# A change to a kernel

A Trainium2 kernel in Tile. Each change is traced through the code before it is run; then its result is given, and at the end why.

## The inputs

From the reference program:

~~~python
D_MODEL = 1024
BATCH = 1
SEQ = 512
DEPTH = 2
CHUNK = 64
Q_BLOCK = 128
N_MIXERS = 2
ATTN_HEADS = 8
ATTN_HEAD_DIM = 64
ATTN_WIDTH = ATTN_HEADS * 2 * ATTN_HEAD_DIM
ROPE_DIM = ATTN_HEAD_DIM // 4
ROPE_THETA = 500000.0
CONV_WIDTH = 3
CONV_CH = D_MODEL
D_FF = -(-8 * D_MODEL // (3 * 256)) * 256
ALPHA = (2 * DEPTH) ** 0.25
BETA = (8 * DEPTH) ** -0.25
N_ATTN_LAYERS = (DEPTH + 1) // 2
N_CONV_LAYERS = DEPTH // 2
LN_EPS = 1e-5
NEG_INF = -1e30
DEPTH_2 = 1
N_HEADS_ATTN = 8
N_KV_HEADS = 2
HEAD_DIM_ATTN = 64
ATTN_GROUP = N_HEADS_ATTN // N_KV_HEADS
WINDOW = 128
ATTN_BLOCK = WINDOW
N_REL_BUCKETS = 32
REL_MAX_DISTANCE = 128
N_HEADS_MLSTM = 4
HEAD_DIM_MLSTM = 128
MLSTM_CHUNK = 64
CONV_WIDTH_2 = 5
ATTN_Q_W = N_HEADS_ATTN * HEAD_DIM_ATTN
ATTN_KV_W = N_KV_HEADS * HEAD_DIM_ATTN
MLSTM_W = N_HEADS_MLSTM * HEAD_DIM_MLSTM
MLSTM_GATE_W = 2 * 2 * N_HEADS_MLSTM
MERGE_W = 2 * D_MODEL
D_IN_PROJ = sum(IN_SPLITS)
N_GROUPS = 4
EXPERTS_PER_GROUP = 8
TOP_K_EXPERT = 2
def setup_inputs(seed=0):
    out = dict(first_inputs(seed))
    for name, value in second_inputs(seed + 1).items():
        if name != "x":
            out[name + "_2"] = value
    return out
def setup_inputs(seed=0):
    import zlib
    import numpy as np
    out = dict(_drawn_inputs(seed))
    spreads = {}
    factors = {'attn_lambda_q2': 5.712,
     'attn_subln_g': 2.909,
     'norm1_g_2': 3.376,
     'attn_q_gain_2': 6.664,
     'attn_k_gain_2': 7.375,
     'attn_sink_2': 8.0,
     'mlstm_conv_b_2': 18.733,
     'mlstm_out_gain_2': 4.933,
     'merge_b_2': 7.072,
     'norm2_g_2': 2.704,
     'b_router_group_2': 3.343,
     'b_router_expert_2': 3.149}
    for name, (base, spread) in spreads.items():
        noise = np.random.default_rng([zlib.crc32(name.encode()), seed]).standard_normal(out[name].shape)
        drawn = base * np.exp(spread * noise) if base else spread * noise
        out[name] = __import__('jax').numpy.asarray(drawn.astype(out[name].dtype))
    for name, factor in factors.items():
        out[name] = (out[name] * factor).astype(out[name].dtype)
    return out
~~~

## The kernel

This version passes the check below. Parts that the changes do not touch are left out, as marked.

~~~python
import math
from contextlib import ExitStack
from itertools import chain, islice
import concourse.bass as bass
import concourse.tile as tile
from concourse import mybir
from concourse._compat import with_exitstack
F32 = mybir.dt.float32
F32R = mybir.dt.float32r
BF16 = mybir.dt.bfloat16
I32 = mybir.dt.int32
U32 = mybir.dt.uint32
# ... lines 13 to 18 left out
P = 128
T = 512
NT = T // P
D = 1024
KD = D // P
# ... lines 24 to 33 left out
def blocks_kernel(ctx: ExitStack, tc: tile.TileContext, a, out):
# ... lines 35 to 41 left out
    psum = ctx.enter_context(tc.tile_pool(name="psum", bufs=4, space=PSUM))
# ... lines 43 to 45 left out
    ring = dense.enter_context(tc.tile_pool(name="ring", bufs=2))
    def pbank(tag, name="pb"):
        return psum.tile([P, T], F32, tag=tag, name=name)
    def split(hi, lo, src):
        act.activation(hi, src, AF.Copy)
        dve.tensor_tensor(out=lo, in0=src, in1=hi.bitcast(F32), op=ALU.subtract)
    class Weights:
        def __init__(self):
            self.plan, self.raw, self.parts, self.n = [], {}, {}, 0
        def add(self, src, kt, cols, gain=None):
            self.plan.append((src, kt, cols, gain))
        def load(self, i):
            if i < len(self.plan) and i not in self.raw:
                src, kt, cols, gain = self.plan[i]
                raw = ring.tile([P, kt, cols], F32, tag="raw", name="raw")
                if callable(src):
                    src(raw)
                else:
                    for k0, k1 in ((0, kt // 2), (kt // 2, kt)) if i == 0 else ((0, kt),):
                        nc.sync.dma_start(raw[:, k0:k1], src[k0 * P:k1 * P].rearrange("(k p) c -> p k c", p=P))
                if gain is not None:
                    nc.gpsimd.tensor_tensor(out=raw, in0=raw, in1=gain().unsqueeze(2).to_broadcast([P, kt, cols]),
                                            op=ALU.mult)
                self.raw[i] = raw
        def prepare(self, i):
            if i < len(self.plan) and i not in self.parts:
                self.load(i)
# ... lines 73 to 76 left out
                for k0, k1 in ((0, hk), (hk, kt))[:kt]:
                    split(hi[:, k0:k1], lo[:, k0:k1], self.raw[i][:, k0:k1])
                self.parts[i] = (hi, lo)
        def get(self):
            i = self.n
            self.n += 1
            self.prepare(i)
            self.load(i + 1)
            self.prepare(i + 1)
            self.load(i + 2)
            return self.parts.pop(i)
    W = Weights()
    def weave(*streams):
        live = [[0, n, g] for g, n in streams]
        while live:
            e = min(live, key=lambda e: e[0] / e[1])
            e[0] += 1
            if next(e[2], live) is live:
                live.remove(e)
    def run(gen):
        for _ in gen:
            pass
    def mm3(ps, ah, al, bh, bl, start, stop):
        pe.matmul(ps, al, bh, start=start, stop=False)
        pe.matmul(ps, ah, bl, start=False, stop=False)
        pe.matmul(ps, ah, bh, start=False, stop=stop)
# ... lines 103 to 129 left out
    def to_T_half(xt, src, t, g):
        ps = psum.tile([P, 4, P], F32, tag="m", name="tp")
        for j in range(4):
            pe.transpose(ps[:, j, :], src[:, j * P:(j + 1) * P], ident)
        split(xt[0][:, 4 * g:4 * g + 4, t * P:(t + 1) * P],
              xt[1][:, 4 * g:4 * g + 4, t * P:(t + 1) * P], ps)
    def to_T(xt, src, t):
        for g in range(2):
            to_T_half(xt, src[:, g * 512:(g + 1) * 512], t, g)
    VEC = {}
    vecs = const.tile([P, P], F32, tag="vecs", name="vecs")
    def load_vectors(pool):
# ... lines 142 to 154 left out
        act.activation(vecs, vps, AF.Copy)
# ... lines 156 to 160 left out
    def make_bias(pool):
# ... lines 162 to 166 left out
        ps = pbank("m", "bps")
        pe.matmul(ps[0:8], tab, oh, start=True, stop=True)
        sb = pool.tile([8, T], F32, tag="pr1", name="sb")
        act.activation(sb, ps[0:8], AF.Copy)
        nc.gpsimd.dma_start(bias_dram, sb)
    class Norm:
        def __init__(self, g, b):
            self.g = lnp.tile([P, D], F32, tag="g", name="g")
            self.b = lnp.tile([P, D], F32, tag="b", name="b")
            nc.gpsimd.dma_start(self.g, bcast_rows(g, D))
            nc.gpsimd.dma_start(self.b, bcast_rows(b, D))
            self.sums = small.tile([P, NT, 2], F32, tag="lns", name="lns", bufs=2)
        def residual(self, t, half, ps):
            sl = X[:, t, half * 512:(half + 1) * 512]
            dve.scalar_tensor_tensor(out=sl, in0=sl, scalar=ALPHA, in1=ps, op0=ALU.mult, op1=ALU.add,
                                     accum_out=self.sums[:, t, half:half + 1])
            self.scr = ps
        def tile(self, t):
            x, s = X[:, t, :], self.sums[:, t]
            nm = small.tile([P, 2], F32, tag="lnm", name="lnm")
            for i, c in enumerate((HALF_MEAN, 1.0)):
                dve.tensor_scalar(out=nm[:, i:i + 1], in0=s[:, 0:1], scalar1=s[:, 1:2], scalar2=-c / D,
                                  op0=ALU.add, op1=ALU.mult)
            ss = small.tile([P, 2], F32, tag="nss", name="nss")
            for hh in range(2):
                act.activation(self.scr, x[:, hh * 512:(hh + 1) * 512], AF.Square, scale=HALF_MEAN,
                               bias=nm[:, 0:1], accum_out=ss[:, hh:hh + 1])
            dve.scalar_tensor_tensor(out=x, in0=x, scalar=nm[:, 1:2], in1=self.g, op0=ALU.add, op1=ALU.mult)
            rs = rms_scale(ss, LN_EPS)
            dve.scalar_tensor_tensor(out=x, in0=x, scalar=rs, in1=self.b, op0=ALU.mult, op1=ALU.add)
    HALF_MEAN = (0.5 / D) ** 0.5
    def rms_half(t, hh, ss, scr):
        act.activation(scr, X[:, t, hh * 512:(hh + 1) * 512], AF.Square, scale=HALF_MEAN,
                       accum_out=ss[:, hh:hh + 1])
    def rms_scale(ss, eps):
        h = small.tile([P, 1], F32, tag="ns1", name="ns1")
        dve.tensor_scalar(out=h, in0=ss[:, 0:1], scalar1=ss[:, 1:2], scalar2=0.5 * eps,
                          op0=ALU.add, op1=ALU.add)
        rs = small.tile([P, 1], F32, tag="nrs", name="nrs")
        newton(rs, h, 1)
        return rs
    def out_parts(nk):
        parts = [(k, min(4, nk - k)) for k in range(0, nk, 4)]
        return parts, (parts if len(parts) == 2 else [parts[-1]] + parts[:-1])
    def plan_out(w, nk, first=None):
        for half, pp in enumerate(out_parts(nk)):
            for k0, kt in (first if half == 0 and first else pp):
                W.add(w[k0 * P:(k0 + kt) * P, half * 512:(half + 1) * 512], kt, 512)
    def out_half0(kh, kl, nk, fin, first=None):
        banks = [None] * NT
        seen = 0
        for k0, kt in first or out_parts(nk)[0]:
            wh, wl = W.get()
            for t in range(NT):
                if banks[t] is None:
                    banks[t] = pbank("g", "po")
                for k in range(kt):
                    mm3(banks[t], kh[:, k0 + k, t * P:(t + 1) * P], kl[:, k0 + k, t * P:(t + 1) * P],
                        wh[:, k, :], wl[:, k, :], seen + k == 0, seen + k == nk - 1)
                if seen + kt == nk:
                    fin(t, 0, banks[t])
                yield
            seen += kt
    def out_half1(kh, kl, nk, fin, done):
        pp = out_parts(nk)[1]
        banks = [None] * NT
        seen = 0
        for k0, kt in pp[:-2]:
            wh, wl = W.get()
            for t in range(NT):
                if banks[t] is None:
                    banks[t] = pbank("g", "po")
                for k in range(kt):
                    mm3(banks[t], kh[:, k0 + k, t * P:(t + 1) * P], kl[:, k0 + k, t * P:(t + 1) * P],
                        wh[:, k, :], wl[:, k, :], seen + k == 0, False)
                yield
            seen += kt
        ws = [(k0, kt) + W.get() for k0, kt in pp[-2:]]
        for t in range(NT):
            if banks[t] is None:
                banks[t] = pbank("g", "po")
            s = seen
            for k0, kt, wh, wl in ws:
                for k in range(kt):
                    mm3(banks[t], kh[:, k0 + k, t * P:(t + 1) * P], kl[:, k0 + k, t * P:(t + 1) * P],
                        wh[:, k, :], wl[:, k, :], s == 0, s == nk - 1)
                    s += 1
# ... lines 254 to 259 stand in the diff
            for evac, (wh, wl) in zip(evacs, ws):
                ps = psum.tile([P, 256], F32, tag="g", name="pq")
                for k in range(KD):
                    mm3(ps, xt[0][:, k, t * P:(t + 1) * P], xt[1][:, k, t * P:(t + 1) * P],
                        wh[:, k, :], wl[:, k, :], k == 0, k == KD - 1)
                evac(t, ps)
                yield
# ... lines 267 to 284 stand in the diff
        load_xt(t)
    with tc.tile_pool(name="att", bufs=2, side="right", reuse_waits="tile") as ap_, \
            tc.tile_pool(name="att1", bufs=1, side="right", reuse_waits="tile") as a1:
        V = a1.tile([P, NT, D], F32, tag="V", name="V")
        oT = (a1.tile([P, KD, T], F32R, tag="oh", name="oh"), a1.tile([P, KD, T], F32R, tag="ol", name="ol"))
        plan_out(a["attn_w_o"][0], KD, WO_FIRST)
        def rotary(x):
            v = x.rearrange("p t (c e) -> p t c e", e=64)
            x1, x2 = v[:, :, :, 0:8], v[:, :, :, 8:16]
            cc = rope[:, 0].unsqueeze(2).to_broadcast([P, NT, 4, 8])
            ss = rope[:, 1].unsqueeze(2).to_broadcast([P, NT, 4, 8])
            tmp = ap_.tile([P, 4, NT * 4, 8], F32, tag="pr1", name="rt")
            tmp = [tmp[:, i].rearrange("p (t c) e -> p t c e", c=4) for i in range(4)]
            for o, i0, i1 in ((0, x1, cc), (1, x2, ss), (2, x2, cc), (3, x1, ss)):
                dve.tensor_tensor(out=tmp[o], in0=i0, in1=i1, op=ALU.mult)
# ... lines 300 to 313 stand in the diff
                pe.transpose(ps[:, t * P:(t + 1) * P], qk[n, h // 2][:, t, h % 2 * P:(h % 2 + 1) * P], ident)
            return ps
        def head_start(h):
            kT = ap_.tile([P, 2, T], F32R, tag="kT", name="kT")
            qT = ap_.tile([P, 2, 2, T], F32R, tag="qT", name="qT")
            up, down = slice(0, 64), slice(64, P)
            ps = head_turned("k", h)
            for c, rows in enumerate((up, down)):
                split(kT[up, c], kT[down, c], ps[rows])
            ps = head_turned("q", h)
            for c, rows in enumerate((up, down)):
                split(qT[up, c, 0], qT[down, c, 0], ps[rows])
                split(qT[down, c, 1], qT[up, c, 1], ps[rows])
            return dict(kT=kT, qT=qT, o=ap_.tile([P, NT, P], F32, tag="o", name="o"),
                        ss=ap_.tile([P, NT], F32, tag="ss", name="ss"))
        def head_scores(u):
            t, qT, kT = u["t"], u["qT"], u["kT"]
            nk = (t + 1) * P
            mx = small.tile([P, 2], F32, tag="mx", name="mx")
            sm = small.tile([P, 2], F32, tag="sm", name="sm")
            S = []
            for c in range(2):
                s = pbank("m", "sc")
                for i in (1, 0):
                    pe.matmul(s[:, :nk], qT[:, c, i, t * P:(t + 1) * P], kT[:, c, :nk], start=i == 1, stop=i == 0)
                dve.memset(s[0:64, nk - 64:nk], NEG)
                dve.reduce_max(out=mx[:, c:c + 1], in_=s[:, :nk], axis=AX.X)
                S.append(s)
            dve.tensor_scalar(out=mx, in0=mx, scalar1=-0.125, scalar2=None, op0=ALU.mult)
            pr = [ap_.tile([P, T], F32, tag=f"pr{c}", name="pr") for c in range(2)]
            for c in range(2):
                act.activation(pr[c][:, :nk], S[c][:, :nk], AF.Exp, bias=mx[:, c:c + 1], scale=0.125,
                               accum_out=sm[:, c:c + 1])
            rc = small.tile([P, 2], F32, tag="rc", name="rc")
            dve.reciprocal(rc, sm)
            cf = small.tile([P, 1], F32, tag="cf", name="cf")
            dve.scalar_tensor_tensor(out=cf, in0=sm[:, 0:1], scalar=nlam, in1=rc[:, 1:2],
                                     op0=ALU.mult, op1=ALU.mult)
            dve.scalar_tensor_tensor(out=pr[0][:, :nk], in0=pr[1][:, :nk], scalar=cf,
                                     in1=pr[0][:, :nk], op0=ALU.mult, op1=ALU.add)
            u["pr"], u["rc"] = pr[0], rc
        def head_turn(u):
            pr, t = u["pr"], u["t"]
            nk = (t + 1) * P
            pt = pbank("m", "pta")
            for b in range(t + 1):
                pe.transpose(pt[:, b * P:(b + 1) * P], pr[:, b * P:(b + 1) * P], ident)
            u["aT"] = ap_.tile([P, T], F32, tag="aT", name="aT", bufs=1)
            act.activation(u["aT"][:, :nk], pt[:, :nk], AF.Copy)
        def head_values(u):
            h, t, rc, o, ss, aT = (u[n] for n in ("h", "t", "rc", "o", "ss", "aT"))
            po = pbank("m", "pov")
            for b in range(t + 1):
                pe.matmul(po[:, :P], aT[:, b * P:(b + 1) * P], V[:, b, h * P:(h + 1) * P],
                          start=b == 0, stop=b == t)
            act.activation(o[:, t, :], po[:, :P], AF.Copy, scale=rc[:, 0:1])
            act.activation(po[:, P:2 * P], po[:, :P], AF.Square, scale=rc[:, 0:1], accum_out=ss[:, t:t + 1])
        def head_norm(u, t0, t1):
            o, ss = u["o"], u["ss"]
            rs = small.tile([P, NT], F32, tag="rs4", name="rs4")
            rsqrt(rs[:, t0:t1], ss[:, t0:t1], t1 - t0, LN_EPS, 1.0 / P)
            for t in range(t0, t1):
                dve.tensor_scalar(out=o[:, t, :], in0=o[:, t, :], scalar1=rs[:, t:t + 1], scalar2=None,
                                  op0=ALU.mult)
        def head_out(u, t0, t1):
            h, o, sl = u["h"], u["o"], slice(t0 * P, t1 * P)
            pt = pbank("m", "pto")
            for t in range(t0, t1):
                pe.transpose(pt[:, t * P:(t + 1) * P], o[:, t, :], ident)
            act.activation(oT[0][:, h, sl], pt[:, sl], AF.Copy, scale=gsub)
            dve.scalar_tensor_tensor(out=oT[1][:, h, sl], in0=pt[:, sl], scalar=gsub,
                                     in1=oT[0][:, h, sl].bitcast(F32), op0=ALU.mult, op1=ALU.subtract)
        def attend():
            units = [dict(h=h, t=t) for h in range(8) for t in range(NT)]
            n = len(units)
            heads = {0: head_start(0)}
            ends = {i: (0, NT) for i in range(NT - 1, n - 1, NT)} | {n - 2: (0, NT - 1), n - 1: (NT - 1, NT)}
            for i in range(n + 2):
                if i < n:
                    u = units[i]
                    h = u["h"]
                    u.update(heads[h])
                    head_scores(u)
                    if u["t"] == 2 and h + 1 < 8:
                        heads[h + 1] = head_start(h + 1)
                    yield
                if i > 1:
                    head_values(units[i - 2])
                    if i - 2 in ends:
                        head_norm(units[i - 2], *ends[i - 2])
                    yield
                if 0 < i <= n:
                    head_turn(units[i - 1])
                    yield
                if i - 3 in ends:
                    head_out(units[i - 3], *ends[i - 3])
            yield
            head_out(units[n - 1], *ends[n - 1])
        norm0 = Norm(a["ln1_g"][0], a["ln1_b"][0])
        gsub = a1.tile([P, 1], F32, tag="gsub", name="gsub")
        nc.sync.dma_start(gsub, a["attn_subln_g"].rearrange("a b -> b a"))
        rope = a1.tile([P, 2, NT, 8], F32, tag="rope", name="rope")
        nc.sync.dma_start(rope, a["c_rope"].rearrange("(t p) c e -> p c t e", p=P))
# ... lines 417 to 429 stand in the diff
        lam2 = a1.tile([P, 2], F32, tag="lam2", name="lam2")
        dve.reduce_sum(out=lam2, in_=lp, axis=AX.X)
        act.activation(lam2, lam2, AF.Exp)
        nlam = a1.tile([P, 1], F32, tag="nlam", name="nlam")
# ... lines 434 to 444 stand in the diff
        run(att)
        run(fill)
        xt = new_xt()
        def done0(t, xt=xt):
            norm0.tile(t)
            to_T(xt, X[:, t, :], t)
        run(out_half1(oT[0], oT[1], KD, norm0.residual, done0))
    def plan_cols(w, c0, n=256, gain=None):
        W.add(w[:, c0:c0 + n], KD, n, gain)
    def proj_T(xt, evac, nk=KD):
        wh, wl = W.get()
        for f in range(2):
            ps = pbank("g", "pT")
            for k in range(nk):
                mm3(ps, wh[:, k, f * P:(f + 1) * P], wl[:, k, f * P:(f + 1) * P],
                    xt[0][:, k], xt[1][:, k], k == 0, k == nk - 1)
            evac(f, ps)
            yield
    def proj_T_first(xt, *evacs):
        ws = [W.get() for _ in evacs]
        ps = [[pbank("g", "pT") for _ in range(2)] for _ in evacs]
        for h0, h1 in ((0, 256), (256, 512)):
            for c, (wh, wl) in enumerate(ws):
                for f in range(2):
                    for k in range(KD):
                        mm3(ps[c][f][:, h0:h1], wh[:, k, f * P:(f + 1) * P], wl[:, k, f * P:(f + 1) * P],
                            xt[0][:, k, h0:h1], xt[1][:, k, h0:h1], k == 0, k == KD - 1)
                    if h1 == 512:
                        evacs[c](f, ps[c][f])
    def plan_ffn(l):
        for c in range(KF // 2):
            plan_cols(a["ffn_w_gate"][l], 256 * c)
            plan_cols(a["ffn_w_up"][l], 256 * c)
        plan_out(a["ffn_w_down"][l], KF)
    def swiglu(l, xt, norm, done, prep=None):
        with tc.tile_pool(name="ffn", bufs=1, side="right", reuse_waits="tile") as fp, \
                tc.tile_pool(name="ffw", bufs=2, side="right", reuse_waits="tile") as fw:
            hh = fp.tile([P, KF, T], F32R, tag="hh", name="hh")
            hl = fp.tile([P, KF, T], F32R, tag="hl", name="hl")
            for c in range(KF // 2):
                sg = [fw.tile([P, T], F32, tag=f"sg{f}", name="sg", bufs=1) for f in range(2)]
                def gate(f, ps):
                    act.activation(sg[f], ps, AF.Silu)
                def up(f, ps):
                    dve.tensor_tensor(out=sg[f], in0=sg[f], in1=ps, op=ALU.mult)
                    split(hh[:, 2 * c + f, :], hl[:, 2 * c + f, :], sg[f])
                if c == 0:
                    proj_T_first(xt, gate, up)
                else:
                    run(proj_T(xt, gate))
                    run(proj_T(xt, up))
            if prep is not None:
                prep(fw)
            run(out_half0(hh, hl, KF, norm.residual))
            run(out_half1(hh, hl, KF, norm.residual, done))
    plan_ffn(0)
    norm1 = Norm(a["ln2_g"][0], a["ln2_b"][0])
    xn = new_xt()
    def done1(t, xt=xn):
        norm1.tile(t)
        to_T(xt, X[:, t, :], t)
    for c in range(4):
        for g in (1, 2, 0):
            plan_cols(a["conv_w_in"][0], 1024 * g + 256 * c)
    plan_out(a["conv_w_out"][0], KD)
    swiglu(0, xt, norm1, done1)
    xt = xn
    with tc.tile_pool(name="cnv", bufs=1, side="right", reuse_waits="tile") as cp, \
            tc.tile_pool(name="cnw", bufs=2, side="right", reuse_waits="tile") as cw:
        yT = (cp.tile([P, KD, T], F32R, tag="yh", name="yh"), cp.tile([P, KD, T], F32R, tag="yl", name="yl"))
        u = [cp.tile([P, T + 2], F32, tag=f"u{i}", name="u") for i in range(4)]
        for i in range(4):
            dve.memset(u[i][:, 0:2], 0.0)
        for c in range(4):
            cg = [cw.tile([P, T], F32, tag=f"cg{f}", name="cg") for f in range(2)]
            yy = [cw.tile([P, T], F32, tag=f"yy{f}", name="yy") for f in range(2)]
            def cgate(f, ps):
                act.activation(cg[f], ps, AF.Copy)
            def conv(f, ps):
                ch, uu, y = 2 * c + f, u[2 * (c % 2) + f], yy[f]
# ... lines 525 to 533 left out
            if c == 0:
                proj_T_first(xt, cgate, conv)
            else:
                run(proj_T(xt, cgate))
                run(proj_T(xt, conv))
            run(proj_T(xt, bgate))
        plan_ffn(1)
        norm2 = Norm(a["ln1_g"][1], a["ln1_b"][1])
        xt = new_xt()
        def done2(t, xt=xt):
            norm2.tile(t)
            to_T(xt, X[:, t, :], t)
        run(out_half0(yT[0], yT[1], KD, norm2.residual))
        run(out_half1(yT[0], yT[1], KD, norm2.residual, done2))
# ... lines 548 to 552 left out
    def done3(t, xt=h1):
# ... lines 554 to 560 left out
        for hh in range(2):
            y = pool.tile([P, 512], F32, tag=f"sg{hh}", name="h1", bufs=1)
            cs = slice(hh * 512, (hh + 1) * 512)
            act.activation(y, X[:, t, cs], AF.Copy, scale=rs)
            to_T_half(xt, y, t, hh)
    GATE_ROWS = ((0, 0), (32, 8), (64, 4), (96, 12))
    def gate_weights(dst):
        raw = ml.tile([P, KD, 16], F32, tag="gmr", name="gmr")
        nc.gpsimd.dma_start(raw, a["w_in_2"][0][:, 2816:2832].rearrange("(k p) c -> p k c", p=P))
        nc.gpsimd.memset(dst, 0.0)
        for col, src in GATE_ROWS:
            dve.tensor_copy(dst[:, :, col:col + 4], raw[:, :, src:src + 4])
    def plan_block2():
# ... lines 574 to 582 left out
        W.add(gate_weights, KD, P, norm1_gain)
        for c in range(2):
            cols(2304 + 256 * c)
        for i, wb in enumerate((a["w_branch_attn_2"][0], a["w_branch_mlstm_2"][0])):
            for c in range(4):
                cols(2832 + 1024 * i + 256 * c)
                W.add(wb[:, 256 * c:256 * c + 256], 4, 256)
# ... lines 590 to 594 left out
    swiglu(1, xt, norm3, done3, prep3)
    lnx.close()
    left = ctx.enter_context(ExitStack())
    ml = left.enter_context(tc.tile_pool(name="ml", bufs=1, side="right", reuse_waits="tile"))
# ... lines 599 to 611 left out
    for i, key in enumerate(("attn_q_gain_2", "attn_k_gain_2")):
# ... lines 613 to 636 left out
    def proj_attn():
        yield from proj_tm(h1, *[lambda t, ps, c=c: act.activation(qa[:, t, 256 * c:256 * c + 256], ps, AF.Copy)
                                 for c in range(2)])
        yield from proj_tm(h1, lambda t, ps: act.activation(kv[:, t, :], ps, AF.Copy))
# ... lines 641 to 647 left out
    def proj_qk_m():
        for c in range(4):
            def conv5(f, ps):
                ch = 2 * c + f
                x = cw_[f]
                act.activation(x[:, 2:T + 2], ps, AF.Copy)
# ... lines 654 to 662 left out
            yield from proj_T(h1, conv5)
    def proj_v_m():
        for c in range(2):
            yield from proj_tm(h1, lambda t, ps: act.activation(
                va_[:, t, 2 * c:2 * c + 2, 0:P], ps.rearrange("p (h e) -> p h e", e=P), AF.Copy))
    def proj_gates():
# ... lines 669 to 674 left out
        gh, gl = W.get()
        ps = pbank("g", "pgm")
        for k in range(KD):
            mm3(ps, gh[:, k], gl[:, k], h1[0][:, k, :], h1[1][:, k, :], k == 0, k == KD - 1)
        act.activation(grow, ps, AF.Identity, bias=gb_)
        yield
    def window_attn():
        up, down = slice(0, 64), slice(64, P)
        def turn(x):
            ps = pbank("m", "wt")
# ... lines 685 to 687 left out
        def parts(dst, rows_hi, rows_lo, ps, rows, i):
            gain = wgain[rows, i:i + 1]
            act.activation(dst[rows_hi], ps[rows], AF.Copy, scale=gain)
            dve.scalar_tensor_tensor(out=dst[rows_lo], in0=ps[rows], scalar=gain, in1=dst[rows_hi].bitcast(F32),
                                     op0=ALU.mult, op1=ALU.subtract)
        ps = turn(kv[:, :, 0:P])
        for g, rows in enumerate((up, down)):
            parts(kT[:, g, 0], up, down, ps, rows, 1)
            parts(kT[:, g, 1], down, up, ps, rows, 1)
        yield
        def queries(i):
            ps = turn(qa[:, :, i * P:(i + 1) * P])
            qT = w2.tile([P, 2, T], F32R, tag="qT", name="qT")
            for j, rows in enumerate((up, down)):
# ... lines 702 to 704 left out
        yield
        units = [dict(t=t, g=i // 2, i=i) for i in range(4) for t in range(NT)]
        for n in range(len(units) + 1):
            if n < len(units):
# ... lines 709 to 713 left out
                yield
            if n > 0:
                yield from window_values(units[n - 1])
    def window_scores(u):
# ... lines 718 to 722 left out
        for j in range(2):
            s = pbank("m", "ws")
# ... lines 725 to 742 left out
    def window_values(u):
# ... lines 744 to 746 left out
        for j in range(2):
            pt = pbank("m", "wpt")
# ... lines 749 to 751 left out
            act.activation(p_[:, :nb * P], pt[:, :nb * P], AF.Copy)
            pT.append(p_)
        yield
# ... lines 755 to 762 left out
        yield
    def branch_T(y, scales=None):
        for i in range(4):
            ps = pbank("m", "btp")
            for t in range(NT):
                pe.transpose(ps[:, t * P:(t + 1) * P], y[:, t, i * P:(i + 1) * P], ident)
            if scales is None:
                split(yT[0][:, i, :], yT[1][:, i, :], ps)
            else:
                act.activation(yT[0][:, i, :], ps, AF.Copy, scale=scales(i))
                dve.scalar_tensor_tensor(out=yT[1][:, i, :], in0=ps, scalar=scales(i),
                                         in1=yT[0][:, i, :].bitcast(F32), op0=ALU.mult, op1=ALU.subtract)
            yield
    run(proj_attn())
# ... lines 777 to 779 left out
    def gemms():
        yield from proj_qk_m()
        yield from proj_v_m()
        yield from proj_gates()
    weave((gemms(), 17), (window_attn(), 50))
    def proj_o():
        for c in range(2):
# ... lines 787 to 791 left out
            yield from proj_tm(h1, gate)
# ... lines 793 to 805 left out
    def gate_rows():
# ... lines 807 to 816 left out
        act.activation(lf, l[64:128], AF.Copy)
# ... lines 818 to 824 left out
        yield
# ... lines 826 to 849 left out
        yield
# ... lines 851 to 858 left out
        for n, (lo, hi) in enumerate(PAIRS):
# ... lines 860 to 862 left out
        yield
        ps = psum.tile([P, 2, NT, 64], F32, tag="m", name="gps")
# ... lines 865 to 867 left out
        act.activation(acol[:, 0:4, :], ps[:, 0], AF.Copy)
        act.activation(floor, ps[:, 1], AF.Exp, scale=-1.0)
        ps = psum.tile([P, 6, 64], F32, tag="m", name="gps2")
        for n in range(6):
            pe.transpose(ps[:, n, :], R[:, n, :], ident[:64, :64])
        act.activation(acol[:, 4:10, :], ps, AF.Copy)
        gp.close()
        yield
    def mlstm_head(h):
# ... lines 877 to 888 left out
        yield
        prev = None
        for i in range(NT + 1):
            if i < NT:
# ... lines 893 to 914 left out
                yield
            if prev is not None:
# ... lines 917 to 927 left out
                act.activation(hh[:, n, :], ov[:, 0, 0:P], AF.Copy, scale=den[:, 0:1])
# ... lines 929 to 932 left out
                yield
# ... lines 934 to 940 left out
        yield
    run(gate_rows())
# ... lines 943 to 946 left out
    def merge(i, out_cb):
        for c in range(4):
# ... lines 949 to 951 left out
            yield from proj_T(h1, gate)
            yield from proj_T(yT, lambda f, ps: out_cb(2 * c + f, tg[f], ps), nk=4)
    def merge_a(d, g, ps):
        dve.scalar_tensor_tensor(out=ua[:, d, :], in0=g, scalar=1.0, in1=ps, op0=ALU.add, op1=ALU.mult)
    def mlstm():
        for h in range(4):
            yield from mlstm_head(h)
    weave((merge(0, merge_a), 16), (mlstm(), 40))
    run(branch_T(om, lambda i: vec("mlstm_out_gain_2", i)))
# ... lines 961 to 969 left out
    run(merge(1, merge_m))
# ... lines 971 to 977 left out
    SLOTS = 64
# ... lines 979 to 981 left out
    RING = [("pcs", "piece")] * 6 + [("ring", t) for t in ("raw", "raw", "whi", "whi", "wlo", "wlo")] \
# ... lines 983 to 1046 left out
    def turn_half(t, hh):
        xT[t, hh] = r2.tile([P, 4, P], F32, tag="xT", name="xT", bufs=3)
        ps = psum.tile([P, 4, P], F32, tag="m", name="rtp")
        for j in range(4):
            pe.transpose(ps[:, j, :], X[:, t, (4 * hh + j) * P:(4 * hh + j + 1) * P], ident)
        act.activation(xT[t, hh], ps, AF.Copy)
# ... lines 1053 to 1081 left out
    GRP = 4
# ... lines 1083 to 1093 left out
    first = []
    def place(t):
# ... lines 1096 to 1100 left out
        if t == 0:
            first.extend(psum.tile([P, 2, GRP * SLOTS], F32, tag="g", name="fst") for _ in range(4))
        oh = groups[0][0]
        for d in range(KD):
            for part, h in enumerate((h2l, h2h)):
                pe.matmul(first[d // 2][:, d % 2], h[:, t, d * P:(d + 1) * P], oh[:, t],
                          start=t + part + d % 2 == 0, stop=t == NT - 1 and part == 1 and d % 2 == 1)
# ... lines 1108 to 1111 left out
    run(out_half0(uT[0], uT[1], KD, fin2))
    wo2 = [W.get() for _ in range(2)]
    for t in range(NT):
        ps = pbank("m", "po")
        for i, (wh, wl) in enumerate(wo2):
            for k in range(4):
                kk = 4 * i + k
                mm3(ps, uT[0][:, kk, t * P:(t + 1) * P], uT[1][:, kk, t * P:(t + 1) * P],
                    wh[:, k, :], wl[:, k, :], kk == 0, kk == KD - 1)
# ... lines 1121 to 1138 left out
    for i, ps in enumerate(first):
        act.activation(groups[0][1][:, 2 * i:2 * i + 2, :], ps, AF.Copy)
# ... lines 1141 to 1163 left out
    for i, s_ in enumerate((s1, s2)):
# ... lines 1165 to 1170 left out
    act.activation(tw3[:, :, :, 0], tok.unsqueeze(2).to_broadcast([P, NT, E_]), AF.Copy)
    act.activation(tw[:, :, 3 * E_:], tok.unsqueeze(2), AF.Copy)
# ... lines 1173 to 1179 left out
    def gather(oh, xg, n, d0, d1):
        per = T // n
        for d in range(d0, d1, per):
            ps = psum.tile([P, per, n], F32, tag="m", name="gat")
            for i in range(per):
                cs = slice((d + i) * P, (d + i + 1) * P)
                for t in range(NT):
                    for part, h in enumerate((h2l, h2h)):
                        pe.matmul(ps[:, i, :], h[:, t, cs], oh[:, t], start=t == 0 and part == 0,
                                  stop=t == NT - 1 and part == 1)
            act.activation(xg[:, d:d + per, :], ps, AF.Copy)
    LOW, HIGH = slice(0, 64), slice(64, 128)
    def slot_rows(n, oh, wt, idx, w):
        ps = psum.tile([SLOTS, n, 4], F32, tag="m", name="sr")
# ... lines 1194 to 1198 left out
        act.activation(w, ps[:, :, 1], AF.Copy)
# ... lines 1200 to 1208 left out
    def hidden(xs, pc_, w, s=None):
        gu = pbank("g", "gu")
# ... lines 1211 to 1214 left out
        s = x2.tile([SLOTS, T], F32, tag="s", name="s") if s is None else s
# ... lines 1216 to 1220 left out
    def turned(s):
        ps = psum.tile([P, 4, SLOTS], F32, tag="m", name="htp")
# ... lines 1223 to 1225 left out
        act.activation(hT, ps, AF.Copy)
        return hT
    def down(hT, pc_, idx):
        y = pbank("g", "y")
        for f in range(4):
            st = dict(start=f == 0, stop=f == 3)
            for c, rows in enumerate((LOW, HIGH)):
                pe.matmul(y[rows], hT[:, f, :], pc_[4 + f // 2][:, f % 2, c * 512:(c + 1) * 512], **st)
        yt = scr[LOW, next(turn) % 2, :]
        for c, rows in enumerate((LOW, HIGH)):
            act.activation(yt[:, c * 512:(c + 1) * 512], y[rows], AF.Copy)
# ... lines 1237 to 1245 left out
    def late_hidden(oh, wt, pc_):
        xr = scr[LOW, 2, :]
        for c in range(2):
            ps = pbank("m", "lg")
            for t in range(NT):
                for part, h in enumerate((h2l, h2h)):
                    pe.matmul(ps[LOW], oh[:, t], h[:, t, c * 512:(c + 1) * 512],
                              start=t == 0 and part == 0, stop=t == NT - 1 and part == 1)
            act.activation(xr[:, c * 512:(c + 1) * 512], ps[LOW], AF.Copy)
        slot_rows(1, lambda t, r: oh[:, t], wt, late_i, late_w)
        xg = scr[:, 3, 0:T].rearrange("p (k n) -> p k n", n=SLOTS)
        ps = psum.tile([P, KD, SLOTS], F32, tag="m", name="ltp")
        for k in range(KD):
            pe.transpose(ps[:, k, :], xr[:, k * P:(k + 1) * P], ident[:64, :64])
        act.activation(xg, ps, AF.Copy)
# ... lines 1261 to 1351 left out
def kernel(**inputs):
    import numpy as np
    import concourse.bacc as bacc
    from concourse.bass_utils import run_bass_kernel_spmd
# ... lines 1356 to 1364 left out
~~~

## The check

Each version is built for the chip and then run in the instruction-level simulator with its race detector on. The run must end, and the outputs must be finite and agree with the reference within bounds. A version can fail by a data race, a semaphore race, a deadlock, NaN or inf, wrong values, a read of memory that it has not written, or a refusal by the build. The simulator fills memory that was never written with NaN and refuses most reads of bytes that still belong to an earlier tile. Tile gives a tile its slot at its first write; tiles of one tag take their slots in the order in which the code first writes them, while other ready work may be reordered; a deadlock over slots is found when the kernel is built.

## Change 1, to the kernel above

~~~diff
--- before.py
+++ after.py
@@ -254,6 +254,25 @@
             fin(t, 1, banks[t])
             done(t)
             yield
+    def plan_wide(w):
+        for k0 in (0, 4):
+            W.add(w[k0 * P:(k0 + 4) * P], 4, 512)
+    def proj_wide(xt, evac):
+        banks = [None] * NT
+        def part(t, j, w):
+            if banks[t] is None:
+                banks[t] = pbank("g", "pq")
+            for k in range(4):
+                kk = 4 * j + k
+                mm3(banks[t], xt[0][:, kk, t * P:(t + 1) * P], xt[1][:, kk, t * P:(t + 1) * P],
+                    w[0][:, k, :], w[1][:, k, :], kk == 0, kk == KD - 1)
+            if j == 1:
+                evac(t, banks[t])
+        for j in range(2):
+            w = W.get()
+            for t in range(NT):
+                part(t, j, w)
+                yield
     def proj_tm(xt, *evacs):
         ws = [W.get() for _ in evacs]
         for t in range(NT):
@@ -267,18 +286,23 @@
     xt = new_xt()
     wq = a["attn_w_qkv"][0]
     def plan_v(c):
-        W.add(wq[:, 2048 + 256 * c:2304 + 256 * c], KD, 256)
+        plan_wide(wq[:, 2048 + 512 * c:2560 + 512 * c])
     def plan_qk(c):
-        W.add(wq[:, 256 * c:256 * c + 256], KD, 256)
-        W.add(wq[:, 1024 + 256 * c:1280 + 256 * c], KD, 256)
-    ATT_WEAVE = ((12, 21), (12, 24), (10, 21), (2, 9), (4, 9), (4, 12), (7, 2))
+        for k0 in (0, 4):
+            def load(raw, k0=k0):
+                for i in range(2):
+                    nc.sync.dma_start(raw[:, :, 256 * i:256 * i + 256],
+                                      wq[k0 * P:(k0 + 4) * P, 1024 * i + 256 * c:1024 * i + 256 * c + 256]
+                                      .rearrange("(k p) c -> p k c", p=P))
+            W.add(load, 4, 512)
+    ATT_WEAVE = ((8, 4), (8, 11), (8, 24), (8, 13), (8, 11), (4, 16), (4, 12), (4, 7))
     WO_FIRST = [(0, 4), (4, 2), (6, 1), (7, 1)]
+    plan_qk(0)
     plan_v(0)
-    for c in range(4):
-        plan_qk(c)
-        if c in (1, 2):
-            plan_v(c)
-    plan_v(3)
+    plan_qk(1)
+    plan_qk(2)
+    plan_v(1)
+    plan_qk(3)
     load_xt(0)
     W.load(0)
     for t in range(1, NT):
@@ -300,14 +324,18 @@
             dve.tensor_tensor(out=x1, in0=tmp[0], in1=tmp[1], op=ALU.subtract)
             dve.tensor_tensor(out=x2, in0=tmp[2], in1=tmp[3], op=ALU.add)
         def proj_v(c):
-            yield from proj_tm(xt, lambda t, ps: act.activation(V[:, t, 256 * c:256 * c + 256], ps, AF.Copy))
+            yield from proj_wide(xt, lambda t, ps: act.activation(V[:, t, 512 * c:512 * c + 512], ps, AF.Copy))
         qk = {}
         def proj_qk(pair):
-            for n in "qk":
-                x = ap_.tile([P, NT, 256], F32, tag=n, name=n, bufs=2 if n == "q" else 1)
-                yield from proj_tm(xt, lambda t, ps: act.activation(x[:, t, :], ps, AF.Copy))
-                rotary(x)
-                qk[n, pair] = x
+            x = {n: ap_.tile([P, NT, 256], F32, tag=n, name=n, bufs=2 if n == "q" else 1) for n in "qk"}
+            def evac(t, ps):
+                for i, n in enumerate("qk"):
+                    act.activation(x[n][:, t, :], ps[:, 256 * i:256 * i + 256], AF.Copy)
+                if t == NT - 1:
+                    for n in "qk":
+                        rotary(x[n])
+                        qk[n, pair] = x[n]
+            yield from proj_wide(xt, evac)
         def head_turned(n, h):
             ps = pbank("m", "pt" + n)
             for t in range(NT):
@@ -417,13 +445,12 @@
         lv = ap_.tile([P, 6, 64], F32, tag="pr1", name="lv")
         for i, n in enumerate(("q1", "k1", "q2", "k2")):
             nc.sync.dma_start(lv[:, i, :], bcast_rows(a["attn_lambda_" + n], 64))
-        first_v = proj_v(0)
+        first = proj_qk(0)
         for t in range(NT):
             split(xt[0][:, :, t * P:(t + 1) * P], xt[1][:, :, t * P:(t + 1) * P],
                   X[:, t, :].rearrange("p (k e) -> p k e", e=P))
             load_x(t)
-            next(first_v)
-        run(first_v)
+            next(first)
         act.mul(gsub, gsub, 1.0 - LAM_INIT)
         lp = lv[:, 4:6]
         dve.tensor_tensor(out=lp, in0=lv[:, 0:4:2, :], in1=lv[:, 1:4:2, :], op=ALU.mult)
@@ -434,11 +461,11 @@
         dve.tensor_tensor(out=nlam, in0=lam2[:, 1:2], in1=lam2[:, 0:1], op=ALU.subtract)
         dve.tensor_scalar(out=nlam, in0=nlam, scalar1=LAM_INIT, scalar2=None, op0=ALU.subtract)
         with tc.manual_schedule(engines={ET.PE}):
-            run(proj_qk(0))
+            run(first)
             load_vectors(ap_)
             make_bias(ap_)
         wo = out_half0(oT[0], oT[1], KD, norm0.residual, WO_FIRST)
-        fill = chain(proj_qk(1), proj_v(1), proj_qk(2), proj_v(2), proj_qk(3), proj_v(3), wo)
+        fill = chain(proj_v(0), proj_qk(1), proj_qk(2), proj_v(1), proj_qk(3), wo)
         att = attend()
         for parts, steps in ATT_WEAVE:
             weave((islice(fill, parts), parts), (islice(att, steps), steps))
~~~

### Trace

1. The diff, in order.
 - New `plan_wide` and `proj_wide`: two ring pieces `[P, 4, 512]`, and four `[P, T]` banks of tag "g" kept open over two passes of four token tiles.
 - `plan_v` covers 512 columns. `plan_qk` supplies a callable that fills a piece with 256 q and 256 k columns by two DMAs. `ATT_WEAVE` and the plan order change.
 - `proj_v` writes 512 columns of `V`. `proj_qk` creates "q" (bufs 2) and "k" (bufs 1) together, and evacuates both from one bank.
 - The opening runs `proj_qk(0)` instead of `proj_v(0)`: four parts beside the `xt` splits, the rest by `run(first)` inside `manual_schedule`.
 - `fill` becomes v0, qk1, qk2, v1, qk3, wo.

2. Does the plan order match consumption? Plan: qk0, v0, qk1, qk2, v1, qk3, each two entries, then the four `WO_FIRST` pieces and the half-1 pieces. Consumption: `first` (qk0), then `chain(proj_v(0), proj_qk(1), proj_qk(2), proj_v(1), proj_qk(3), wo)`. Each `proj_wide` calls `W.get()` twice. Entries 0–1, 2–3, up to 10–11 match, and wo starts at 12. `plan_out` comes before the first `get`, so `load(i + 2)` finds its entries.

3. Are the weight bytes right? `if callable(src): src(raw)` writes `raw[:, :, 0:256]` from columns 256c and `raw[:, :, 256:512]` from 1024+256c, rows `k0*P` to `(k0+4)*P`, giving `[P, 4, 256]` each time. `k0=k0` is bound per definition and `c` per call. All 512 columns are written before `split` reads them. V takes 2048 to 2559, then 2560 to 3071. A piece has 4*512 = 2048 floats, the old 8*256, so the ring does not grow. Closed.

4. Are the split ring slots recycled safely? Lines 73–76, which allocate hi and lo, are left out; `RING` lists two each of "raw", "whi" and "wlo". At the `get` for j=1, piece i+1 is prepared into the slot of piece i-1, whose four parts have all been written into the code already. No piece is held beyond its pass. Closed by `w = W.get()` standing inside `for j`.

5. PSUM groups. For t=0, j=0 gives kk 0..3 with start only at kk=0; j=1 gives kk 4..7 with stop only at kk=7. One output is 512 fp32, exactly one bank, as the Trainium skill's PSUM page allows. That page warns that `first_mm` clears a whole bank × quadrant; here each bank holds a single group, so interleaving t=0..3 opens four groups in four different banks. The operands are an `[P,128]` stationary slice and a `[P,512]` moving slice, both split parts, as in `out_half0`. ScalarE reading PSUM and writing SBUF is legal.

6. Do four open "g" banks starve anything? Attention uses only "m", and `load_vectors`' left-out bank cannot be checked; `make_bias` prints `pbank("m", "bps")`. The next projection's bank t needs only the previous `evac(t, ...)`, already written. wo starts only after qk3's last evacuation. Closed by the chain's order.

7. The opening. At t, `split(xt[0][:, :, t * P:...` precedes `next(first)`, and part(t, 0) reads only token tile t. Four `next` calls end at part(3, 0); `run(first)` supplies the second `get` and parts 5–8. `rope` is loaded earlier. Its rotary tiles of tag "pr1" follow the last reads of `lv`, as the `lp` reduction stands before the manual block. `qk["q",0]` and `qk["k",0]` exist before `attend` starts.

8. Attention steps by hand. There is one yield at i=0, two at i=1 and three from i=2; through i (1 to 31) the count is 3i. `head_scores(i)` is in step 3(i-1)+1 for i ≥ 2. `head_start` for heads 1..7 (i = 2, 6, 10, 14, 18, 22, 26) stands in steps 4, 16, 28, 40, 52, 64, 76. Stage ends under the new constants are 4, 15, 39, 52, 63, 79, 91, 98.
 - qk1 is finished by 15 and needed at 16; qk2 by 39 and needed at 40; qk3 by 63 and needed at 64.
 - The first `head_values` is step 5, after all of v0. Head 4's first is unit 16 at i=18, step 53, after v1 ends at 52.
 - `islice` stops after the eighth item, and the last evac with rotary precedes that yield, so each assignment to `qk` is made in its own stage.

9. Output projection. `head_out` of head 3 runs at the resume into step 55, before piece (0,4) at stage 6. Head 5's (unit 23, i=26) runs in step 79, before piece (4,2) in stage 7. Head 6's (unit 27, i=30) runs in step 91, before piece (6,1). Step 98 exhausts `attend`, which has 97 yields, so head 7 is complete before `run(fill)` issues (7,1). The constants fit exactly.

10. The single "k" buffer. Is a new k written before the old one's last reads? k[1] is written in stage 2, after step 4; k[3] in stage 5, after step 52. k[2] is in stage 3: parts 5–8 write it, attention steps 16–39. In `weave`, fill part 5 runs when attention has made 12 of 24 steps: 4/8 = 12/24, and `min` takes the first stream on a tie. So the first write of k[2] is coded just after step 27, and `head_start(3)`, reading k[1], is step 28. The k[2] write must wait for a reader coded later.

11. Is that wait a cycle? The needed work is the four transposes of `head_turned("k", 3)` on PE. Before them PE has part 5's matmuls and `head_scores(10)`, neither reading k[2]. The "m" tiles in order are: two of scores(9), pov(7), pta(8), two of scores(10), then the k turn. Taken in coded order, the scores(10) banks are free after the exps of step 25, and the k turn's after pov(7)'s two ScalarE reads of step 26. All are coded before the waiting evacuation, so even an in-order ScalarE has finished them. k[1] is released once the transposes finish, and the evacuation proceeds.

12. Does waiting hold anything else those transposes need? The waiting evac keeps only "g" bank 0; parts 6–8 already have their own banks. q[2] has the second "q" slot, as q[0] was last read in step 4. Rotary's "pr1" tiles for pair 2 come at part 8, after 21 attention steps, behind step 28. No chain returns to k[2]; the slot is taken at first write, so the early `tile()` call does not matter.

13. Remaining places. The "q" and "k" shapes are unchanged, so the attention pool does not grow. `V[:, t, 512c:512c+512]` for c = 0, 1 covers all 1024 columns. Two ScalarE reads evacuate one bank, both tracked before its next use.

14. Weighing. The riskiest access is the first write of k[2], coded one step before the last reads of k[1]; it closes because `pe.transpose` for head 3 depends on nothing behind that write. All other reads follow their writers, by exact step counts. The forecast is a pass, with a slot deadlock as the residual risk.

Verdict before the run: it passes the check (chance of passing: 82 in 100).

### Result

The version passed the check. It also gave the right result on a Trainium2 chip.

## Why change 1 passed

A near version read memory that it had not written, or went out of bounds:

~~~text
RuntimeError: Attempt to read data for sbuf tensor ol_97 (id: 14) accessed memory that's uninitialized
~~~

From that version to this one:

~~~diff
--- before.py
+++ after.py
@@ -296,5 +296,5 @@
                                       .rearrange("(k p) c -> p k c", p=P))
             W.add(load, 4, 512)
-    ATT_WEAVE = ((8, 4), (8, 11), (8, 24), (8, 13), (8, 11), (4, 16), (4, 12), (4, 5), (3, 2))
+    ATT_WEAVE = ((8, 4), (8, 11), (8, 24), (8, 13), (8, 11), (4, 16), (4, 12), (4, 7))
     WO_FIRST = [(0, 4), (4, 2), (6, 1), (7, 1)]
     plan_qk(0)
~~~

The two versions differ only at the end of attention, where `out_half0` reads `oT` while `attend` is still filling it. `attend` yields 97 times. Head 7's first three token tiles are written by `head_out(units[i - 3], *ends[i - 3])` at i = 33, on the resume into step 97; its last tile is written by the closing `head_out(units[n - 1], *ends[n - 1])`, on call 98.

The eight stages end at steps 4, 15, 39, 52, 63, 79, 91 and 98. Stage 7 ends at 91, where head 6 is written, and stage 8, `(4, 7)`, takes only the four parts of piece (6,1). Piece (7,1) is left to `run(fill)`, coded after `run(att)`.

The near version ended `(4, 5), (3, 2)`. Its stage 8 stopped at step 96, and stage 9 took three parts of (7,1). `weave` breaks the 0/3 against 0/2 tie toward the first stream, so the part for t = 0 is coded before step 97. `mm3` reads `al` first, and that is `oT[1]`, named "ol": the message names `ol_97`. The message gives no row; the step count gives head 7, since heads 0 to 6 are written by step 91 and the part of (7,1) for t = 0 is the only one coded before its writer.

The rule comes from the code and the message: a tile's bytes must be written in the code before the matmul part that reads them.

The trace in hindsight. The forecast was right. Step 9 decided it: it places head 6's `head_out` in step 91 and head 7's end at call 98, before `run(fill)` issues (7,1). Its counts recompute. It did not say that head 7's first three tiles come at step 97, the exact edge the near version crossed. Step 14 ranked the k[2] slot first; the run shows no deadlock there, which agrees with steps 10 to 12: part 5 is coded after step 27, and head 3's transposes are in step 28. Step 4 leaned on the left-out lines that allocate hi and lo, and step 6 on the left-out body of `load_vectors`; the pass settles both for this version.

To carry over. When a change retunes the counts that interleave a producer generator with its consumer, count the producer's yields to each write and place the first consumer part of every stage against them, including which stream a tie favours.
